# A change to a kernel

A Trainium2 kernel in Tile. Each change is traced through the code before it is run; then its result is given, and at the end why.

## The inputs

From the reference program:

~~~python
D_MODEL = 2048
BATCH = 1
SEQ = 256
DEPTH = 1
S5_WIDTH = D_MODEL // 2
S5_GROUP = 16
S5_GROUPS = S5_WIDTH // S5_GROUP
S5_STATE = 64
S5_DT_MIN = 0.001
S5_DT_MAX = 0.1
DN_HEADS = 8
DN_DK = 128
DN_DV = 128
DN_QK_WIDTH = DN_HEADS * DN_DK
DN_V_WIDTH = DN_HEADS * DN_DV
DN_CONV = 4
DN_CHUNK = 64
DN_DT_MIN = 0.001
DN_DT_MAX = 0.1
FFN_DIM = 5632
FFN_CONV = 3
NORM_EPS = 1e-6
OFF_U = S5_WIDTH
OFF_QKV = OFF_U + 2 * DN_QK_WIDTH + DN_V_WIDTH
OFF_Z = OFF_QKV + DN_V_WIDTH
OFF_BETA = OFF_Z + DN_HEADS
OFF_ALPHA = OFF_BETA + DN_HEADS
OFF_GS = OFF_ALPHA + D_MODEL
N_IN = OFF_GS + D_MODEL
SPLITS = [OFF_U, OFF_QKV, OFF_Z, OFF_BETA, OFF_ALPHA, OFF_GS]
HEAD_DIM_A = 64
HQ_A = 16
HKV_A = 4
GQA_GROUP = HQ_A // HKV_A
WINDOW = 128
ROPE_THETA = 10000.0
H_B = 4
DK_B = D_MODEL // 2 // H_B
DV_B = D_MODEL // H_B
GK_RANK = 16
GK_NORMALIZER = 16.0
CHUNK = 64
D_FF = ((8 * D_MODEL // 3 + 255) // 256) * 256
CONV_WIDTH = 3
EPS = 1e-6
Q_A = HQ_A * HEAD_DIM_A
QK_B = H_B * DK_B
def setup_inputs(seed=0):
    out = dict(first_inputs(seed))
    for name, value in second_inputs(seed + 1).items():
        if name != "x":
            out[name + "_2"] = value
    return out
def setup_inputs(seed=0):
    import zlib
    import numpy as np
    out = dict(_drawn_inputs(seed))
    spreads = {}
    factors = {'mix_norm_w': 3.919,
     's5_log_dt': 35.352,
     's5_a_re': 64.0,
     's5_a_im': 35.064,
     's5_b_re': 48.536,
     's5_b_im': 50.488,
     's5_c_re': 49.088,
     's5_c_im': 49.408,
     'dn_norm_w': 7.907,
     'ffn_norm_w': 3.538,
     'mix_norm_pre_2': 5.133,
     'mix_norm_post_2': 8.0,
     'attn_sinks_2': 64.0,
     'b_gk_2': 4.35,
     'gla_norm_2': 8.0,
     'ffn_norm_pre_2': 21.259,
     'ffn_norm_post_2': 34.486,
     'conv_b_2': 21.312}
    for name, (base, spread) in spreads.items():
        noise = np.random.default_rng([zlib.crc32(name.encode()), seed]).standard_normal(out[name].shape)
        drawn = base * np.exp(spread * noise) if base else spread * noise
        out[name] = jnp.asarray(drawn.astype(out[name].dtype))
    for name, factor in factors.items():
        out[name] = (out[name] * factor).astype(out[name].dtype)
    return out
~~~

## The kernel

This version passes the check below. Parts that the changes do not touch are left out, as marked.

~~~python
import numpy as np
import concourse.bass as bass
import concourse.tile as tile
from concourse import mybir
F32 = mybir.dt.float32
F32R = mybir.dt.float32r
I32 = mybir.dt.int32
A = mybir.AluOpType
AF = mybir.ActivationFunctionType
PSUM = bass.MemoryType.PSUM
DRAM = bass.MemoryType.DRAM
P = 128
L = 256
DM = 2048
KT = DM // P
EPS = 1e-6
NEG = -1.0e30
MAGIC = 12582912.0
PI2 = float(np.float32(6.2831849))
HALF_FF = 22
class Job:
    def __init__(self, name, kt, groups, form="F", k0=0):
        self.name, self.kt, self.groups, self.form, self.k0 = name, kt, groups, form, k0
def _pair(base, n):
    return [[base + 2 * i, base + 2 * i + 1] for i in range(n // 2)]
# ... lines 26 to 59 left out
SOURCE = {
# ... lines 61 to 73 left out
JOB_SRC = {j: s for s, js in SOURCE.items() for j in js}
def chunk_list(job):
    out = []
    for gi, g in enumerate(job.groups):
        step = 8 if len(g) == 2 else 16
        for k in range(0, job.kt, step):
            out.append((gi, k, min(step, job.kt - k)))
    return out
def pack_offsets():
    off, sizes = {}, {}
    for j in job_list():
        src = JOB_SRC[j.name]
        at = sizes.get(src, 0)
        for gi, k, nk in chunk_list(j):
            off[j.name, gi, k] = at
            at += P * nk * P * len(j.groups[gi])
        sizes[src] = at
    return off, sizes
QA_HEADS = [0, 4, 1, 5, 2, 6, 3, 7, 8, 12, 9, 13, 10, 14, 11, 15]
def tile_columns(src, w):
    if src == "w_in":
        pad = np.zeros((w.shape[0], P), w.dtype)
        pad[:, 0:8] = w[:, 5120:5128]
        pad[:, 32:40] = w[:, 5128:5136]
        return [w[:, :1024], pad, w[:, 1024:5120], w[:, 5136:]]
    if src == "w_in_2":
        pad = np.zeros((w.shape[0], P), w.dtype)
        pad[:, :16] = w[:, 5632:5648]
        qa = w[:, :1024].reshape(-1, 16, 64)[:, QA_HEADS].reshape(-1, 1024)
        return [qa, w[:, 1024:5632], pad, w[:, 5648:]]
    return [w]
# ... lines 105 to 125 left out
def cols(v):
    return np.ascontiguousarray(v.reshape(-1, P).T)
def taps(w):
    k, c = w.shape
    return w.reshape(k, c // P, P).transpose(2, 1, 0).reshape(P, -1)
def rows8(v):
    out = np.zeros((P, 1), v.dtype)
    out[:8, 0] = v
    return out
PV = [
# ... lines 136 to 139 left out
PV_OFF = {}
# ... lines 141 to 144 left out
PV_N = _n
def s5_state(v):
    return np.ascontiguousarray(v.reshape(32, P).T)
def s5_blocks(v):
    out = np.zeros((2, 64, 32, 2, 16), v.dtype)
    v = v.reshape(32, 2, 64, 16)
    for e in range(2):
        out[e, :, :, e, :] = v[:, e].transpose(1, 0, 2)
    return out.reshape(P, 1024)
def constants():
# ... lines 155 to 161 left out
    c0 = np.concatenate([c["ident"], c["ones"], z], 1)
    tri = np.where(i[:, None] <= i[None, :], 0.0, NEG)
    a = [tri, np.zeros((P, P))]
    for n in (16, 32, 64):
        bi, bj = i[:, None] // n, i[None, :] // n
        a.append(-((bi == bj + 1) & (bi % 2 == 1)).astype(np.float32))
    a.append(np.broadcast_to(2 * np.arange(P), (P, P)))
    ca = np.concatenate(a, 1).astype(np.float32)
    q, kk = i[:, None], i[None, :]
    m = [np.where(kk > q, 0.0, NEG), np.where(kk <= q, 0.0, NEG)]
    m.append(((q // 64 == kk // 64) & (q <= kk)).astype(np.float32))
# ... lines 173 to 180 left out
    inv = np.float32(10000.0) ** (-np.arange(0, 64, 2, dtype=np.float32) / np.float32(64))
    m.append(inv[i % 32][:, None])
    cb = np.concatenate(m, 1).astype(np.float32)
    return c0, ca, cb
C0_N = 272
CA_N = 768
CB_N = 769
def pieces(v, n):
    out = []
    for _ in range(n):
        m, e = np.frexp(v)
        p = float(np.ldexp(np.trunc(m * 4096), e - 12))
        out.append(p)
        v -= p
    return out, float(v)
class StopBuild(Exception):
    pass
class Kern:
    def __init__(self, tc, ap, taps=None, stop=None):
        self.tc, self.ap, self.nc = tc, ap, tc.nc
        self.taps, self.stop = taps or {}, stop
        self.V, self.S, self.G, self.T = self.nc.vector, self.nc.scalar, self.nc.gpsimd, self.nc.tensor
        self.off, _ = pack_offsets()
        self.jobs = {j.name: j for j in job_list()}
        self.bg = []
        self.rate = {}
        self.fg = []
        self.forced = {}
        self.pool_lo = 0
    def tt(self, out, a, b, op, eng=None):
        (eng or self.V).tensor_tensor(out=out, in0=a, in1=b, op=op)
    def ts(self, out, a, s1, op0, s2=None, op1=None, eng=None):
        kw = {} if op1 is None else dict(op1=op1)
        (eng or self.V).tensor_scalar(out=out, in0=a, scalar1=s1, scalar2=s2, op0=op0, **kw)
    def stt(self, out, a, s, b, op0, op1):
        self.V.scalar_tensor_tensor(out=out, in0=a, scalar=s, in1=b, op0=op0, op1=op1)
    def act(self, out, a, f, scale=1.0, bias=0.0, accum=None):
        kw = {} if accum is None else dict(accum_out=accum)
        self.S.activation(out, a, f, bias=bias, scale=scale, **kw)
    def dma(self, out, a):
        self.nc.sync.dma_start(out, a)
    def tap(self, name, t):
        if name in self.taps:
            self.dma(self.taps[name], t)
    def sbt(self, shape, dt=F32, tag=None, bufs=1, name=None):
        return self.sb.tile(shape, dt, tag=tag, bufs=bufs, name=name or tag)
    def bank(self, i):
        return self.banks[:, i]
    def pv(self, name, i=0, n=1):
        o, _ = PV_OFF[name]
        return self.pvt[:, o + i:o + i + n]
    def step(self):
        for lst in (self.fg, self.bg):
            for g in list(lst):
                try:
                    for _ in range(self.rate.get(id(g), 1)):
                        next(g)
                except StopIteration:
                    lst.remove(g)
    def finish(self, g, why):
        n = 0
        while g in self.bg or g in self.fg:
            self.step()
            n += 1
        if n:
            self.forced[why] = n
    def flush(self):
        while self.fg:
            for g in list(self.fg):
                try:
                    next(g)
                except StopIteration:
                    self.fg.remove(g)
    def spawn(self, g, rate=1):
        self.bg.append(g)
        self.rate[id(g)] = rate
        return g
    MOD_EVERY = {"up1a": 2, "dw1a": 3, "up1b": 2, "dw1b": 3, "qb": 2, "kb": 2, "vb": 2, "og": 2, "ga": 2, "gb": 2, "wba": 2, "wbb": 2}
    def plan(self, names):
# ... lines 260 to 262 left out
        for nm in names:
            j = self.jobs[nm]
            self.job_start[nm] = len(self.units)
            for ci, (gi, k, nk) in enumerate(chunk_list(j)):
                since += 1
                if (ci >= 4 or nm != "up1a") and mods < 96 and since >= self.MOD_EVERY.get(nm, 1 << 30):
                    self.units.append((len(self.chunks), None, 0, 0))
                    self.chunks.append((j, mods, None, 0, 0))
                    mods, since = mods + 1, 0
                nf = len(j.groups[gi])
# ... lines 273 to 279 left out
    def fetch(self, upto):
        while self.dma_at < min(upto, len(self.chunks)):
            j, gi, k, nk, nf = self.chunks[self.dma_at]
            n = nk * nf * P
            if k is None:
                t = self.sbt([P, DM], F32, "raw", self.RAWB, "raw")
                self.dma(t, self.ap["wmod"][gi * P:gi * P + P])
# ... lines 287 to 295 left out
    def split(self, upto):
        while self.split_at < min(upto, len(self.units)):
            u = self.split_at
            c, k, a, nk = self.units[u]
            self.fetch(c + self.RAWB)
            if k is None:
                r = self.raws[c]
                m = self.chunks[c][1]
# ... lines 304 to 317 left out
    def run(self, name, rhs, evac, ready=None):
        if name not in self.job_start:
            raise StopBuild
        j = self.jobs[name]
        u = self.job_start[name]
        T = self.T
        cur = None
        while u < len(self.units) and self.chunks[self.units[u][0]][0] is j:
            c, k, a, nk = self.units[u]
            if k is None:
                self.split(u + 1)
                u += 1
                continue
            _, gi, _, _, nf = self.chunks[c]
            self.split(u + self.HB - 1)
            if k == 0:
                cur = self.pmain.tile([P, 2, 512], F32, tag="main", bufs=2, name="main")
            hi, lo = self.his.pop(u), self.los.pop(u)
            w = nf * P
            st = 4 // nf
            for b in range(0, nk, st):
                if ready is not None:
                    while not ready(k + min(nk, b + st) - 1):
                        self.step()
                        self.forced[name] = self.forced.get(name, 0) + 1
                for kk in range(b, min(nk, b + st)):
                    x = rhs(k + kk)
                    first, last = k + kk == 0, k + kk == j.kt - 1
                    if j.form == "F":
                        for f in range(nf):
                            s = slice(kk * w + f * P, kk * w + f * P + P)
                            T.matmul(cur[:, f, :], hi[:, s], x, start=first, stop=False)
                            T.matmul(cur[:, f, 0:L], lo[:, s], x[:, 0:L], start=False, stop=last)
                    else:
                        s = slice(kk * w, kk * w + w)
                        for h in range(2):
                            xh, xl = x[:, h * P:h * P + P], x[:, L + h * P:L + h * P + P]
                            T.matmul(cur[:, h, :w], xh, hi[:, s], start=first, stop=False)
                            T.matmul(cur[:, h, :w], xh, lo[:, s], start=False, stop=False)
                            T.matmul(cur[:, h, :w], xl, hi[:, s], start=False, stop=last)
                self.step()
            u += 1
            if k + nk == j.kt:
                self.fg.append(evac(gi, cur))
    def halves(self, ps, nf=2, out=None):
        lo = self.sbt([P, 2, L], F32, "evlo", 1, "evlo")
        out = self.sbt([P, 2, L], F32, "ev", 3, "ev") if out is None else out
        self.S.copy(lo[:, :nf], ps[:, :nf, L:])
        self.tt(out[:, :nf], ps[:, :nf, :L], lo[:, :nf], A.add)
        return out
    def rsqrt(self, y, x, t):
        self.ts(t.bitcast(I32), x.bitcast(I32), 1, A.logical_shift_right)
        self.ts(y.bitcast(I32), t.bitcast(I32), -1.0, A.mult, 1597463007.0, A.add)
        self.ts(x, x, -0.5, A.mult)
        for _ in range(4):
            self.tt(t, y, y, A.mult)
            self.tt(t, t, x, A.mult)
            self.stt(y, t, 1.5, y, A.add, A.mult)
    def roundn(self, out, a, m=MAGIC, eng=None):
        self.ts(out, a, m, A.add, m, A.subtract, eng)
    def exp(self, out, x, n, t):
# ... lines 379 to 389 left out
        self.stt(out, t, 1.0, x, A.add, A.mult)
    def turns(self, th, tmp, hi=None):
        c, rest = pieces(1.0 / (2.0 * np.pi), 2)
        h, l, p, r, acc = tmp[:5]
# ... lines 394 to 396 left out
        self.stt(acc, th, rest, acc, A.mult, A.add)
        first = True
        for a, k in ((l, c[0]), (h, c[1]), (h, c[0])):
            self.ts(p, a, k, A.mult)
            self.roundn(r, p)
            self.tt(p, p, r, A.subtract)
            if hi is not None:
                self.roundn(r, p, 192.0)
                self.tt(p, p, r, A.subtract)
                if first:
                    self.ts(hi, r, 0.0, A.add)
                else:
                    self.tt(hi, hi, r, A.add)
                first = False
            self.tt(acc, acc, p, A.add)
            yield
        if hi is not None:
            self.roundn(r, hi)
            self.tt(hi, hi, r, A.subtract)
# ... lines 416 to 419 left out
    def token_rows(self, bank, col, acc, n=1):
        for h in range(2):
            self.T.matmul(bank[:, col + h:col + h + 1], acc[:, h * P:h * P + P], self.ones[:, 0:1], start=True, stop=True)
    def spread(self, bank, at, r, dg):
        for h in range(2):
            self.ts(dg[:, h], self.ident, r[:, h:h + 1], A.mult)
        for h in range(2):
            self.T.matmul(bank[:, at + h * P:at + h * P + P], self.ones, dg[:, h], start=True, stop=True)
    def build(self, ctx):
        tc, ap = self.tc, self.ap
        self.RAWB, self.HB = 3, 4
        self.sb = ctx.enter_context(tc.tile_pool(name="sb", bufs=1))
        self.pmain = ctx.enter_context(tc.tile_pool(name="pmain", bufs=2, space=PSUM))
        self.pbg = ctx.enter_context(tc.tile_pool(name="pbg", bufs=1, space=PSUM))
        self.banks = self.pbg.tile([P, 4, 512], F32, name="banks")
        self.dr = ctx.enter_context(tc.tile_pool(name="dr", bufs=1, space=DRAM))
# ... lines 436 to 454 left out
    def dram(self, name, shape):
        return self.dr.tile(shape, F32, tag=name, name=name, bufs=1)
    def xrhs(self, k):
        return self.xs[:, k, :]
    def square_into(self, acc, x, sq, first, scale=None):
        n = x.shape[1]
        G = self.G
        for i in range(n):
            if first and i == 0:
                self.tt(acc, x[:, i], x[:, i], A.mult, G)
            else:
                self.tt(sq[:, i], x[:, i], x[:, i], A.mult, G)
                self.tt(acc, acc, sq[:, i], A.add, G)
    def split_scaled(self, k, x, w):
        hi, lo = self.xs[:, k, 0:L], self.xs[:, k, L:]
        self.act(hi, x, AF.Copy, scale=w)
        self.stt(lo, x, w, hi.bitcast(F32), A.mult, A.subtract)
    def split_into(self, dst, x, scale=1.0):
        hi, lo = dst[:, 0:L], dst[:, L:]
        self.act(hi, x, AF.Copy, scale=scale)
        if scale == 1.0:
            self.tt(lo, x, hi.bitcast(F32), A.subtract)
        else:
            self.stt(lo, x, scale, hi.bitcast(F32), A.mult, A.subtract)
    def rms_rows(self, bank, acc):
        self.token_rows(bank, 0, acc)
        self.rms_finish(bank[:, 0:2], bank)
    def rms_finish(self, sums, bank):
        sm = self.sm
        self.ts(sm[:, 0:2], sums, 1.0 / DM, A.mult, EPS, A.add)
        self.rsqrt(sm[:, 2:4], sm[:, 0:2], sm[:, 4:6])
        dg = self.sbt([P, 2, P], F32, "dg")
        self.spread(bank, 256, sm[:, 2:4], dg)
        self.S.copy(self.R, bank[:, 256:512])
    def rbc(self, n):
        return self.R.unsqueeze(1).to_broadcast([P, n, L])
    def block1(self):
        ap = self.ap
        V, S, G, T = self.V, self.S, self.G, self.T
        self.big = self.sbt([P, 11264], F32, "big")
        self.X = self.sbt([P, 4096], F32, "X")
        self.ys32 = self.sbt([P, 4096], F32, "ysp")
        self.small = self.sbt([P, 2048], F32, "small")
        self.tmp = self.sbt([P, 3584], F32, "tmp")
        self.pc = self.sbt([P, CB_N], F32, "pc")
        x = self.big[:, 0:4096].rearrange("p (k t) -> p k t", t=L)
        self.dma(x[:, 0:2], ap["x"][:, 0:2])
        self.dma(x[:, 2:4], ap["x"][:, 2:4])
        self.fetch(1)
        self.dma(x[:, 4:8], ap["x"][:, 4:8])
        self.dma(x[:, 8:16], ap["x"][:, 8:16])
        self.c0_load()
        self.fetch(2)
        sq = self.tmp[:, 0:2048].rearrange("p (k t) -> p k t", t=L)
        bk = [self.bank(2), self.bank(3)]
        for k in range(KT):
            self.split_scaled(k, x[:, k], self.pv("mixw", k))
            s = sq[:, k % 8]
            self.tt(s, x[:, k], x[:, k], A.mult, G if k % 2 else None)
            for h in range(2):
                T.matmul(bk[h][:, 0:1], s[:, h * P:h * P + P], self.ones[:, 0:1], start=k == 0, stop=k == KT - 1)
        self.dma(self.pc[:, 0:CA_N], ap["ca"])
        self.rms_finish(self.banks[:, 2:4, 0], self.bank(1))
        self.u = self.X[:, 0:2048].rearrange("p (k t) -> p k t", t=L)
        self.z = self.X[:, 2048:4096].rearrange("p (k t) -> p k t", t=L)
        self.qkv = self.big[:, 0:6144].rearrange("p (k t) -> p k t", t=L)
        self.ba = self.sbt([P, L], F32, "dg", name="ba")
        self.d_gs = self.dram("d_gs", [8, P, 512])
        self.d_z = self.dram("d_z", [4, P, 512])
        self.d_gdn = self.dram("d_gdn", [8, P, 512])
        self.d_m1 = self.dram("d_m1", [16, P, L])
        self.u_done = 0
        s5 = self.spawn(self.s5_task())
        self.run("u", self.xrhs, self.ev_u)
        self.run("ba", self.xrhs, self.ev_ba)
        for i, nm in enumerate("qkv"):
            self.run(nm, self.xrhs, lambda g, ps, i=i: self.ev_qkv(8 * i + 2 * g, ps))
        self.run("z", self.xrhs, self.ev_z)
        self.run("gs", self.xrhs, lambda g, ps: self.ev_gate(self.d_gs, g, ps, 1.0))
        self.finish(s5, "s5")
        self.flush()
        ysp = self.sbt([P, 8, 512], F32R, "ysp", name="ysp")
        for k in range(8):
            y = self.u[:, k]
            self.act(y, y, AF.Gelu)
            self.split_into(ysp[:, k], y)
        if "y_s5" in self.taps:
            self.tap("y_s5", self.u)
        self.small = self.sbt([P, 2048], F32, "small")
        dn = self.spawn(self.dn_task(), 2)
        self.run("glu", lambda k: ysp[:, k], self.ev_glu)
        self.run("gdn", self.xrhs, lambda g, ps: self.ev_gate(self.d_gdn, g, ps, 2.0))
        self.finish(dn, "dn")
        self.flush()
        ydn = self.sbt([P, 8, 512], F32R, "ysp", name="ydn")
        for k in range(8):
            self.split_into(ydn[:, k], self.qkv[:, k])
        self.tap("y_dn", self.qkv[:, 0:8])
        self.merge_load(0)
        self.run("dnp", lambda k: ydn[:, k], self.ev_dnp)
        self.flush()
        x = self.X.rearrange("p (k t) -> p k t", t=L)
        for i in range(4):
            self.dma(x[:, 4 * i:4 * i + 4], ap["x"][:, 4 * i:4 * i + 4])
        self.x = x
        self.sc = self.sbt([P, DM], F32, "small", name="sc")
        self.dma(self.sc, bass.AP(ap["c"].tensor, 0, [[0, P], [1, DM]]))
        self.act(self.sc, self.sc, AF.Silu)
        self.run("wout", self.xrhs, self.ev_wout)
        self.flush()
        self.tap("x_mid", self.x)
        self.rms_rows(self.bank(3), self.acc[0])
        for k in range(KT):
            self.split_scaled(k, x[:, k], self.pv("ffnw", k))
        self.ffn("1")
    def ev_u(self, g, ps):
        raw = self.halves(ps)
        yield
        self.tt(self.u[:, 2 * g:2 * g + 2], raw, self.rbc(2), A.mult, self.G)
        self.u_done = g + 1
    def ev_ba(self, g, ps):
        raw = self.halves(ps, 1)
        yield
        self.tt(self.ba, raw[:, 0], self.R, A.mult, self.G)
    def ev_qkv(self, t, ps):
        raw = self.halves(ps)
        yield
        self.tt(raw, raw, self.rbc(2), A.mult, self.G)
        yield
        yield
        for i in range(2):
            self.act(self.qkv[:, t + i], raw[:, i], AF.Copy, scale=self.pv("dnconv", 4 * (t + i) + 3))
        yield
        for i in range(2):
            o = self.qkv[:, t + i]
            for s in (1, 2, 3):
                self.stt(o[:, s:], raw[:, i, :L - s], self.pv("dnconv", 4 * (t + i) + 3 - s), o[:, s:], A.mult, A.add)
            yield
        yield
        self.act(self.qkv[:, t:t + 2], self.qkv[:, t:t + 2], AF.Silu)
    def ev_z(self, g, ps):
        raw = self.halves(ps)
        yield
        self.tt(raw, raw, self.rbc(2), A.mult, self.G)
        yield
        yield
        self.act(raw, raw, AF.Silu)
        yield
        yield
        self.dma(self.d_z[g], raw)
    def ev_gate(self, dst, g, ps, c):
        raw = self.halves(ps)
        yield
        self.tt(raw, raw, self.rbc(2), A.mult, self.G)
        yield
        yield
        self.act(raw, raw, AF.Tanh, scale=0.5)
        yield
        self.ts(raw, raw, c, A.mult, c, A.add, self.G)
        yield
        yield
        self.dma(dst[g], raw)
    def ev_glu(self, f, ps):
        gl = self.tmp[:, 3072 + L * (f % 2):3072 + L * (f % 2) + L]
        self.dma(gl, self.d_gs[f // 2][:, L * (f % 2):L * (f % 2) + L])
        raw = self.halves(ps)
        yield
        self.act(raw[:, 1], raw[:, 1], AF.Tanh, scale=0.5)
        yield
        self.stt(raw[:, 0], raw[:, 1], 1.0, raw[:, 0], A.add, A.mult)
        yield
        self.tt(raw[:, 0], raw[:, 0], gl, A.mult, self.G)
        yield
        self.dma(self.d_m1[f], raw[:, 0])
    def merge_load(self, g):
        b = 1024 * (g % 2)
        t = self.tmp[:, b:b + 1024].rearrange("p (a k t) -> p a k t", a=2, t=L)
        self.dma(t[:, 0], self.d_gdn[g].rearrange("p (k t) -> p k t", t=L))
        self.dma(t[:, 1], self.d_m1[2 * g:2 * g + 2].rearrange("k p t -> p k t"))
        self.ml = getattr(self, "ml", {})
        self.ml[g] = t
    def ev_dnp(self, g, ps):
        if g < 7:
            self.merge_load(g + 1)
        t = self.ml.pop(g)
        raw = self.halves(ps)
        yield
        self.tt(raw, raw, t[:, 0], A.mult, self.G)
        yield
        self.tt(raw, raw, t[:, 1], A.add, self.G)
        yield
        yield
        for i in range(2):
            self.split_into(self.xs[:, 2 * g + i], raw[:, i], 0.25)
    def ev_wout(self, g, ps):
        raw = self.halves(ps)
        yield
        x = self.x[:, 2 * g:2 * g + 2]
        self.tt(x, x, raw, A.add)
        yield
        sq = self.tmp[:, 0:512].rearrange("p (k t) -> p k t", t=L)
        self.square_into(self.acc[0], x, sq, g == 0)
    def s5_task(self):
        ap, V, S, G, T = self.ap, self.V, self.S, self.G, self.T
        sp = self.small[:, 0:1280].rearrange("p (a n) -> p a n", n=32)
        c = [sp[:, i] for i in range(40)]
        tmp = self.tmp
# ... lines 662 to 680 left out
        self.tt(fl, li, dt, A.mult)
        yield from self.turns(fl, c[10:15], fh)
        e, k, sg, ph, p2, a = c[10:16]
        self.tt(e, fh, fl, A.add)
# ... lines 685 to 726 left out
        def b3(x):
            return x.rearrange("p (s n) -> p s n", n=32)
        def wcol(x):
            return x.unsqueeze(2).to_broadcast([P, 32, 32])
# ... lines 731 to 736 left out
        def cmul(o, o2, x, y, p, q, op, op2):
            self.tt(o, x, p, A.mult, G)
            self.tt(t3, y, q, A.mult)
            yield
            self.tt(o, o, t3, op, G)
            yield
            self.tt(o2, y, p, A.mult, G)
            self.tt(t3, x, q, A.mult)
            yield
            self.tt(o2, o2, t3, op2, G)
            yield
        yield from cmul(w0, w1, br, bi, crb, cib, A.subtract, A.add)
        yield from cmul(v0, v1, w0, w1, arb, aib, A.subtract, A.add)
        yield from cmul(c2, c3, c0, c1, arb, aib, A.add, A.subtract)
        mag2 = c[23]
        self.tt(mag2, mag, mag, A.mult)
# ... lines 753 to 770 left out
        def tables(j):
# ... lines 772 to 788 left out
            self.act(cs, r, AF.Sin, scale=-PI2, bias=half_pi)
        yield from tables(0)
        for j in range(8):
            while self.u_done <= j // 2:
                yield
            cs, sn = (cs0, sn0) if j % 2 == 0 else (cs1, sn1)
# ... lines 795 to 802 left out
                            T.matmul(o, bt[at:at + 32, j % 4, w], ue[at:at + 32, x], start=x == 0, stop=x == 1)
                yield
                pr, pi = self.banks[:, 0:2, 0:P], self.banks[:, 0:2, P:L]
                s = slice(2 * hf, 2 * hf + 2)
                for o, x, y in ((t1, pr, cs), (t2, pi, sn), (t3, pi, cs), (t4, pr, sn)):
                    self.tt(o[:, s], x, y[:, s], A.mult)
                yield
            self.tt(t1, t1, t2, A.add, G)
            self.tt(t3, t3, t4, A.subtract, G)
            yield
            if j < 7:
                nxt = tables(j + 1)
                next(nxt)
                yield
            for t in (t1, t3):
                for i in range(4):
                    m = mag2[:, 4 * j + i:4 * j + i + 1]
                    V.tensor_tensor_scan(t[:, i], m.to_broadcast([P, P]), t[:, i], 0.0, A.mult, A.add)
                yield
            if j < 7:
                next(nxt)
            self.tt(t2, t1, cs, A.mult)
            self.tt(t1, t1, sn, A.mult)
            yield
            self.stt(t4, t3, -1.0, sn, A.mult, A.mult)
            self.tt(t3, t3, cs, A.mult)
            yield
            yb = self.bank(2)
            terms = ((t2, 0), (t4, 0), (t1, 1), (t3, 1))
            for i in range(4):
                s = slice(32 * i, 32 * i + 32)
                T.matmul(yb[s, 0:P], direct[:, j, s], ue[:, 0], start=True, stop=False)
            for n, (t, w) in enumerate(terms):
                for i in range(4):
                    T.matmul(yb[32 * i:32 * i + 32, 1:P], cmat[:, 2 + w, 4 * j + i], t[:, i, 0:P - 1], start=False, stop=n == 3)
            for n, (t, w) in enumerate(terms):
                for i in range(4):
                    T.matmul(yb[32 * i:32 * i + 32, P:L], cmat[:, w, 4 * j + i], t[:, i], start=n == 0, stop=n == 3)
            if j < 7:
                for _ in nxt:
                    yield
            yield
            self.stt(ue, ue, self.pv("s5d", j), yb[:, 0:L].rearrange("p (e m) -> p e m", e=2), A.mult, A.add)
    def dn_task(self):
        V, S, G, T = self.V, self.S, self.G, self.T
        sm, tmp, big = self.small, self.tmp, self.big
        row = sm[0:8]
        beta, ax, tr, g0 = (row[:, L * i:L * i + L] for i in range(4))
        g1 = row[:, 1024:1152]
        rqk, bk = row[:, 1152:1664], row[:, 1664:1920]
        rq, rk = rqk[:, 0:L], rqk[:, L:]
        tokc = sm[:, 1920:1968].rearrange("p (a h) -> p a h", h=8)
        mask = self.pc[:, 0:256]
        lvl = [self.pc[:, 256 + P * i:384 + P * i] for i in range(3)]
        LT = big[:, 6144:7680].rearrange("p (h n) -> p h n", n=384)
        AT = big[:, 7680:9216].rearrange("p (h n) -> p h n", n=384)
        TD = big[:, 9216:10240].rearrange("p (h n) -> p h n", n=P)
        TT = big[:, 10240:11264].rearrange("p (h n) -> p h n", n=P)
        q, k, v = (self.qkv[:, 8 * i:8 * i + 8] for i in range(3))
        def sel(h):
            return self.ident[0:8, h:h + 1].to_broadcast([8, P])
        def pick(h):
            return self.pick[:, 7 - h:15 - h]
        for i in range(4):
            self.dma(self.z[:, 2 * i:2 * i + 2], self.d_z[i].rearrange("p (k t) -> p k t", t=L))
        self.act(beta, self.ba[0:8], AF.Tanh, scale=0.5)
        S.copy(ax, self.ba[32:40])
        yield
        self.ts(beta, beta, 0.5, A.mult, 0.5, A.add)
        self.ts(ax, ax, self.pv("dtb")[0:8], A.add)
        yield
        ea = sm[0:8, 1968:1969]
        self.act(tr, ax, AF.Abs)
        self.act(tr, tr, AF.Exp, scale=-1.0)
        self.act(ea, self.pv("alog")[0:8], AF.Exp)
        yield
        self.ts(tr, tr, 1.0, A.add)
        yield
        self.act(tr, tr, AF.Ln)
        yield
        self.stt(ax, ax, 0.0, tr, A.max, A.add)
        self.ts(ax, ax, ea, A.mult, -1.0, A.mult)
        one = self.ones[0:8, 0:1]
        V.tensor_tensor_scan(g0, one.to_broadcast([8, L]), ax, 0.0, A.mult, A.add)
        V.tensor_tensor_scan(g1, one.to_broadcast([8, P]), ax[:, P:], 0.0, A.mult, A.add)
        bs = self.bank(3)
        for i, x in enumerate((q, k)):
            for h in range(8):
                sq = tmp[:, L * (h % 2):L * (h % 2) + L]
                self.act(sq, x[:, h], AF.Square)
                yield
                T.matmul(bs[0:8, L * i:L * i + L], pick(h), sq, start=h == 0, stop=h == 7)
        yield
        x8, t8 = tmp[0:8, 512:1024], tmp[0:8, 1024:1536]
        self.ts(x8, bs[0:8, :], EPS, A.add)
        self.rsqrt(rqk, x8, t8)
        self.ts(rq, rq, float(P ** -0.5), A.mult)
        yield
        self.tt(bk, beta, rk, A.mult)
        yield
        bt = self.bank(2)
        for i, x in enumerate((rk[:, 0:P], rk[:, P:], g0[:, 0:P], g1, beta[:, 0:P], beta[:, P:])):
            T.transpose(bt[:, 8 * i:8 * i + 8], x, self.ident[0:8, 0:8])
        yield
        self.V.tensor_copy(tokc, bt[:, 0:48].rearrange("p (a h) -> p a h", h=8))
        d_lt = self.dram("d_lt", [P, 1536])
        d_t = self.dram("d_t", [64, 256])
        d_tt = self.dram("d_tt", [64, 256])
        ex = [tmp[:, 1536 + 384 * i:1920 + 384 * i] for i in range(2)]
        Lb, Tb, TTb, pr = (sm[0:64, L * i:L * i + L] for i in (4, 5, 6, 7))
# ... lines 913 to 916 left out
        def dview(t):
            return t if isinstance(t, bass.AP) else t[:]
        for B in range(2):
            for hb in range(4):
                h = 4 * B + hb
                R, Bb, Kb, Qb = (self.bank(i) for i in range(4))
                T.matmul(R[:, 0:L], sel(h), g0, start=True, stop=True)
                T.matmul(R[:, L:384], sel(h), g1, start=True, stop=True)
                T.matmul(Bb[:, 0:L], sel(h), bk, start=True, stop=True)
                T.matmul(Bb[:, L:], sel(h), rq, start=True, stop=True)
                for o, x in ((Kb, k), (Qb, q)):
                    T.matmul(o[:, 0:L], k[:, h, 0:P], x[:, h], start=True, stop=True)
                    T.matmul(o[:, L:384], k[:, h, P:], x[:, h, P:], start=True, stop=True)
                yield
                e = ex[hb % 2]
# ... lines 932 to 988 left out
            Y = [tmp[:, 0:512], tmp[:, 512:1024]]
            Y = [y.rearrange("p (h n) -> p h n", n=P) for y in Y]
            for li in range(3):
                by = [self.bank(0), self.bank(1)]
                for qd in range(2):
                    for i in range(4):
                        n = 4 * qd + i
                        T.matmul(by[qd][:, P * i:P * i + P], LT[:, n // 2, L * (n % 2):L * (n % 2) + P], TD[:, n], start=True, stop=True)
                yield
                bd = [None, None]
                for qd in range(2):
                    m = lvl[li].unsqueeze(1).to_broadcast([P, 4, P])
                    self.tt(Y[qd], by[qd].rearrange("p (h n) -> p h n", n=P), m, A.mult)
                    yield
                    bd[qd] = [self.bank(2 - 2 * qd), self.bank(3 - 2 * qd)]
                    for i in range(4):
                        n = 4 * qd + i
                        if li < 2:
                            T.matmul(bd[qd][0][:, P * i:P * i + P], TT[:, n], Y[qd][:, i], start=True, stop=True)
                        T.matmul(bd[qd][1][:, P * i:P * i + P], Y[qd][:, i], TT[:, n], start=True, stop=True)
                yield
                for qd in range(2):
                    for x, D in zip(bd[qd], (TD, TT)):
                        if D is TD and li == 2:
                            continue
                        d = D[:, 4 * qd:4 * qd + 4]
                        self.tt(d, d, x.rearrange("p (h n) -> p h n", n=P), A.add)
                        yield
            vb = v[:, 4 * B:4 * B + 4]
            vh = [vb[:, :, P * i:P * i + P] for i in range(2)]
            bx = self.bank(0)
            b4 = bx.rearrange("p (h n) -> p h n", n=P)
            for hb in range(4):
                T.matmul(b4[:, hb], TT[:, 2 * hb], vh[0][:, hb], start=True, stop=True)
            yield
            S.copy(vh[0], b4)
            yield
            bx = self.bank(1)
            b4 = bx.rearrange("p (h n) -> p h n", n=P)
            for hb in range(4):
                T.matmul(b4[:, hb], LT[:, hb, P:L], vh[0][:, hb], start=True, stop=True)
            yield
            self.tt(vh[1], vh[1], b4, A.subtract)
            yield
            bx = self.bank(0)
            b4 = bx.rearrange("p (h n) -> p h n", n=P)
            for hb in range(4):
                T.matmul(b4[:, hb], TT[:, 2 * hb + 1], vh[1][:, hb], start=True, stop=True)
            yield
            S.copy(vh[1], b4)
            yield
            bs = self.bank(3)
            for pr2 in range(2):
                bo = self.bank(1 + pr2).rearrange("p (h t) -> p h t", t=L)
                for i in range(2):
                    hb = 2 * pr2 + i
                    T.matmul(bo[:, i], vh[0][:, hb], AT[:, hb, 0:L], start=True, stop=False)
                    T.matmul(bo[:, i, P:], vh[1][:, hb], AT[:, hb, L:], start=False, stop=True)
                yield
                o = q[:, 4 * B + 2 * pr2:4 * B + 2 * pr2 + 2]
                sq = tmp[:, 512 * pr2:512 * pr2 + 512].rearrange("p (h t) -> p h t", t=L)
                self.act(sq, bo, AF.Square)
                S.copy(o, bo)
                yield
                for i in range(2):
                    hb = 2 * pr2 + i
                    T.matmul(bs[0:8, 0:L], pick(hb), sq[:, i], start=hb == 0, stop=hb == 3)
            yield
            x8, t8, r8 = tmp[0:8, 1024:1280], tmp[0:8, 1280:1536], row[:, 1152:1408] if B else ax
            r8 = ax
            self.ts(x8, bs[0:8, 0:L], 1.0 / P, A.mult, EPS, A.add)
            self.rsqrt(r8, x8, t8)
            yield
            yield
            for pr2 in range(2):
                br = self.bank(pr2).rearrange("p (h t) -> p h t", t=L)
                for i in range(2):
                    T.matmul(br[:, i], sel(2 * pr2 + i), r8, start=True, stop=True)
                yield
                a = 4 * B + 2 * pr2
                o = q[:, a:a + 2]
                self.stt(o, o, self.pv("dnnorm"), self.z[:, a:a + 2], A.mult, A.mult)
                yield
                self.tt(o, o, br, A.mult)
                yield
    def ffn(self, b):
        for h in "ab":
            act = self.sbt([P, HALF_FF, 512], F32R, "big", name="act" + b + h)
            done = set()
            self.run("up" + b + h, self.xrhs, lambda g, ps: self.ev_up(b, 22 * (h == "b") + g, g, act, done, ps))
            self.run("dw" + b + h, lambda k: act[:, k], lambda g, ps: self.ev_down(b + h, g, ps), lambda k: k in done)
        self.flush()
    def ev_up(self, b, f, i, act, done, ps):
        raw = self.halves(ps)
        yield
        if b == "1":
            self.tt(raw, raw, self.rbc(2), A.mult, self.G)
# ... lines 1086 to 1127 left out
    def shift_split(self, x, a, r, sh):
        for k in range(KT):
            t = self.tmp[:, L * (k % 4):L * (k % 4) + L]
            hi, lo = self.xs[:, k, 0:L], self.xs[:, k, L:]
            self.stt(t, x[:, k], a[:, k:k + 1], r, A.mult, A.mult)
            self.act(hi, t, AF.Identity, bias=sh[:, k:k + 1])
            self.stt(lo, t, sh[:, k:k + 1], hi.bitcast(F32), A.add, A.subtract)
    def modulation(self, i):
        assert self.mods >= 16 * i + 16, (self.mods, i)
        m = self.mod[:, 16 * i:16 * i + 16]
        self.tt(m, m, self.pv("bmod", 16 * i, 16), A.add)
        return m
    def block2(self):
        ap = self.ap
        V, S, G, T = self.V, self.S, self.G, self.T
# ... lines 1143 to 1166 left out
        def residual():
            for k in range(KT):
                self.stt(self.x[:, k], self.x[:, k], self.pv("finw", k), br[:, L:], A.mult, A.mult)
                if k % 4 == 3:
                    yield
            self.tap("x1", self.x)
            self.dma(d_x, self.X)
        self.fg.append(residual())
# ... lines 1175 to 1192 left out
        self.run("va", self.xrhs, lambda g, ps: self.ev_tokens(self.va, ps))
        self.flush()
        at = self.spawn(self.attention_task())
        self.run("gk", self.xrhs, self.ev_gk)
        self.run("qb", self.xrhs, lambda g, ps: self.ev_plain(self.qb[:, 2 * g:2 * g + 2], ps))
        self.run("kb", self.xrhs, lambda g, ps: self.ev_plain(self.kb[:, 2 * g:2 * g + 2], ps))
        self.run("vb", self.xrhs, lambda g, ps: self.ev_tokens(self.vb[:, :, L * g:L * g + L], ps))
        self.run("og", self.xrhs, self.ev_og)
        self.finish(at, "attention")
        gla = self.spawn(self.gla_task())
        self.run("ga", self.xrhs, lambda g, ps: self.ev_gate2(self.d_ga, g, ps))
        self.run("gb", self.xrhs, lambda g, ps: self.ev_gate2(self.d_gb, g, ps))
        self.flush()
        self.load(0, [self.d_ga])
        self.run("wba", lambda k: self.ya[:, k], self.ev_wba)
        self.finish(gla, "gla")
        self.flush()
        if "y_gla" in self.taps:
            y = self.taps["y_gla"].rearrange("p (k t) -> p k t", t=L)
            for k in range(KT):
                self.dma(y[:, k], self.ob(k))
# ... lines 1214 to 1216 left out
        self.run("wbb", self.xrhs, self.ev_wbb)
        self.flush()
        for k in range(KT):
            self.split_into(self.xs[:, k], self.x[:, k], 0.5)
        x1 = three(big[:, 0:4096])
        self.dma(big[:, 0:4096], d_x)
        self.run("wout2", self.xrhs, self.ev_wout2)
        self.flush()
        g1 = self.modulation(2)
        sh2, sc2 = self.modulation(3), self.modulation(4)
# ... lines 1227 to 1239 left out
        self.shift_split(x1, a2, self.R, sh2)
        self.tap("x2", big[:, 0:4096])
        self.dma(d_x, big[:, 0:4096])
        self.ffn("2")
# ... lines 1244 to 1249 left out
        for k in range(KT):
            self.stt(self.x[:, k], self.x[:, k], gw[:, k:k + 1], self.R, A.mult, A.mult)
            self.tt(x2[:, k], x2[:, k], self.x[:, k], A.add, G if k % 3 == 2 else None)
            if k % 4 == 3:
                self.dma(ap["out"][:, k - 3:k + 1], x2[:, k - 3:k + 1])
    def ob(self, k):
        h, t = divmod(k, 4)
        return (self.qb if t < 2 else self.kb)[:, 2 * h + t % 2]
    def ev_plain(self, out, ps):
        self.halves(ps, out=out)
        return
        yield
    def ev_tokens(self, out, ps):
        self.S.copy(out, ps[:, :, 0:L])
        return
        yield
    def ev_gk(self, g, ps):
        raw = self.halves(ps, 1)
        yield
        self.G.tensor_copy(self.gklr, raw[0:16, 0])
    def ev_og(self, g, ps):
        raw = self.halves(ps)
        yield
        t = self.tmp[:, 1536 + 512 * (g % 2):2048 + 512 * (g % 2)].rearrange("p (k t) -> p k t", t=L)
        self.act(t, raw, AF.Tanh, scale=0.5)
        yield
        self.stt(t, t, 1.0, raw, A.add, A.mult)
        yield
        self.dma(self.d_og[g], t)
    def ev_gate2(self, dst, g, ps):
        raw = self.halves(ps)
        yield
        self.act(raw, raw, AF.Tanh, scale=0.5)
        yield
        self.ts(raw, raw, 1.0, A.mult, 1.0, A.add, self.G)
        yield
        yield
        self.dma(dst[g], raw)
    def load(self, g, srcs):
        b = 1536 + 1024 * (g % 2)
        t = self.tmp[:, b:b + 512 * len(srcs)].rearrange("p (a k t) -> p a k t", a=len(srcs), t=L)
        for i, s in enumerate(srcs):
            self.dma(t[:, i], s[g].rearrange("p (k t) -> p k t", t=L))
        self.ml = getattr(self, "ml", {})
        self.ml[g] = t
    def ev_wba(self, g, ps):
        if g < 7:
            self.load(g + 1, [self.d_ga])
        t = self.ml.pop(g)
        raw = self.halves(ps)
        yield
        self.tt(raw, raw, t[:, 0], A.mult, self.G)
        yield
        yield
        self.dma(self.d_m2[g], raw)
    def ev_wbb(self, g, ps):
        if g < 7:
            self.load(g + 1, [self.d_gb, self.d_m2])
        t = self.ml.pop(g)
        raw = self.halves(ps)
        yield
        self.tt(raw, raw, t[:, 0], A.mult, self.G)
        yield
        self.tt(self.x[:, 2 * g:2 * g + 2], raw, t[:, 1], A.add, self.G)
    def ev_wout2(self, g, ps):
        x = self.x[:, 2 * g:2 * g + 2]
        self.halves(ps, out=x)
        yield
        sq = self.tmp[:, 0:512].rearrange("p (k t) -> p k t", t=L)
        self.square_into(self.acc[0], x, sq, g == 0)
    def attention_task(self):
        V, S, G, T = self.V, self.S, self.G, self.T
# ... lines 1322 to 1332 left out
        yield
        yield from self.turns(th, w)
        half_pi = self.sm[:, 10:11]
        V.memset(half_pi, float(np.pi / 2))
# ... lines 1337 to 1342 left out
        for x in [self.ka] + [self.qa[:, 2 * i:2 * i + 2] for i in range(4)]:
            bk = self.bank(0).rearrange("p (k t) -> p k t", t=L)
            for i in range(2):
                T.matmul(bk[:, i], swap, x[:, i], start=True, stop=True)
            yield
            self.tt(tt, bk, snb, A.mult)
# ... lines 1349 to 1352 left out
            yield
        self.tap("qa", X[:, 0:2048])
        sm = self.sbt([P, 24], F32, "asm")
        for t in range(8):
# ... lines 1357 to 1360 left out
            for e in range(2):
                s = slice(64 * e, 64 * e + 64)
                T.matmul(bs[e][:, 0:P], self.qa[s, t, 0:P], self.ka[s, kt, 0:P], start=True, stop=True)
                T.matmul(bs[e][:, P:384], self.qa[s, t, P:], self.ka[s, kt], start=True, stop=True)
            yield
            m, nm, den, es = (sm[:, 4 * i:4 * i + 4] for i in range(4))
# ... lines 1367 to 1395 left out
            for e in range(2):
                s = slice(64 * e, 64 * e + 64)
                v = slice(64 * (2 * kt + e), 64 * (2 * kt + e) + 64)
                T.matmul(bo[s, 0:L], self.va[:, 0, v], pt[e][:, 0:L], start=True, stop=False)
                T.matmul(bo[s, P:L], self.va[:, 1, v], pt[e][:, L:384], start=False, stop=True)
            yield
            self.split_into(self.ya[:, t], bo[:, 0:L])
            yield
    def gla_task(self):
        V, S, G, T = self.V, self.S, self.G, self.T
# ... lines 1406 to 1409 left out
        for i in range(4):
            bk = self.bank(i % 2).rearrange("p (k t) -> p k t", t=L)
            for n in range(2):
                t = 2 * i + n
                T.matmul(bk[:, n], self.wgk[:, P * t:P * t + P], self.gklr, start=True, stop=True)
            yield
            for n in range(2):
# ... lines 1417 to 1443 left out
        AT = [X[:, 2560 + 384 * i:2944 + 384 * i] for i in range(2)]
# ... lines 1445 to 1450 left out
        for h in range(4):
# ... lines 1452 to 1507 left out
            for t in range(4):
                o = bo[t // 2][:, L * (t % 2):L * (t % 2) + L]
                v = slice(512 * h + P * t, 512 * h + P * t + P)
                T.matmul(o, self.vb[:, 0, v], a[:, 0:L], start=True, stop=False)
                T.matmul(o[:, P:], self.vb[:, 1, v], a[:, L:], start=False, stop=True)
                if t % 2:
                    yield
# ... lines 1515 to 1534 left out
            for i in range(2):
                T.matmul(bn[:, L + P * i:L + P * i + P], self.ones, dg[:, i], start=True, stop=True)
            for i, o in enumerate((q, k)):
                for n in range(2):
# ... lines 1539 to 1544 left out
def arrays(inp):
# ... lines 1546 to 1550 left out
    vec = {
        "mixw": cols(g["mix_norm_w"][0]), "ffnw": cols(g["ffn_norm_w"][0]), "finw": cols(g["final_norm_w"]),
        "dnconv": taps(g["dn_conv_w"][0]), "dnnorm": cols(g["dn_norm_w"][0]), "conv1": taps(g["ffn_conv_w"][0]),
        "s5d": cols(g["s5_d"][0]), "alog": rows8(g["dn_a_log"][0]), "dtb": rows8(g["dn_dt_bias"][0]),
        "bmod": cols(g["b_mod_2"][0]), "mixpre": cols(g["mix_norm_pre_2"][0]), "mixpost": cols(g["mix_norm_post_2"][0]),
        "ffnpre": cols(g["ffn_norm_pre_2"][0]), "ffnpost": cols(g["ffn_norm_post_2"][0]),
        "bgk": cols(g["b_gk_2"][0]), "glan": cols(g["gla_norm_2"][0]), "conv2": taps(g["conv_w_2"][0]),
        "convb": cols(g["conv_b_2"][0]), "sinks": np.broadcast_to(g["attn_sinks_2"][0][QA_HEADS], (P, 16)),
    }
    out["pv"] = np.concatenate([vec[n] for n, _ in PV], 1)
    assert out["pv"].shape[1] == PV_N
    out["c0"], out["ca"], out["cb"] = constants()
    rep = np.broadcast_to(g["s5_log_dt"][0][:, None], (64, 64))
    out["s5p"] = np.concatenate([s5_state(rep), s5_state(g["s5_a_re"][0]), s5_state(g["s5_a_im"][0])], 1)
    out["s5b"] = np.concatenate([s5_blocks(g["s5_b_re"][0]), s5_blocks(g["s5_b_im"][0])], 1)
# ... lines 1566 to 1571 left out
def kernel(**inputs):
# ... lines 1573 to 1577 left out
    for name, a in arrays(inputs).items():
        feed["in_" + name] = a
        ap[name] = nc.dram_tensor("in_" + name, a.shape, mybir.dt.from_np(a.dtype), kind="ExternalInput").ap()
    ap["out"] = nc.dram_tensor("out_y", (P, KT, L), F32, kind="ExternalOutput").ap()
# ... lines 1582 to 1588 left out
~~~

## The check

Each version is built for the chip and then run in the instruction-level simulator with its race detector on. The run must end, and the outputs must be finite and agree with the reference within bounds. A version can fail by a data race, a semaphore race, a deadlock, NaN or inf, wrong values, a read of memory that it has not written, or a refusal by the build. The simulator fills memory that was never written with NaN and refuses most reads of bytes that still belong to an earlier tile. Tile gives a tile its slot at its first write; tiles of one tag take their slots in the order in which the code first writes them, while other ready work may be reordered; a deadlock over slots is found when the kernel is built.

## Change 1, to the kernel above

~~~diff
--- before.py
+++ after.py
@@ -524,27 +524,33 @@
         self.d_gdn = self.dram("d_gdn", [8, P, 512])
         self.d_m1 = self.dram("d_m1", [16, P, L])
         self.u_done = 0
-        s5 = self.spawn(self.s5_task())
+        s5, dn = self.s5_task(), None
+        def mixers():
+            yield from s5
+            self.s5_done = True
+            self.tap("y_s5", self.u)
+            while self.qkv_done < 12:
+                yield
+            yield from self.dn_task()
+        self.s5_done, self.qkv_done = False, 0
+        mix = self.spawn(mixers(), 2)
         self.run("u", self.xrhs, self.ev_u)
         self.run("ba", self.xrhs, self.ev_ba)
         for i, nm in enumerate("qkv"):
             self.run(nm, self.xrhs, lambda g, ps, i=i: self.ev_qkv(8 * i + 2 * g, ps))
         self.run("z", self.xrhs, self.ev_z)
         self.run("gs", self.xrhs, lambda g, ps: self.ev_gate(self.d_gs, g, ps, 1.0))
-        self.finish(s5, "s5")
-        self.flush()
+        while not self.s5_done:
+            self.step()
+            self.forced["s5"] = self.forced.get("s5", 0) + 1
         ysp = self.sbt([P, 8, 512], F32R, "ysp", name="ysp")
         for k in range(8):
             y = self.u[:, k]
             self.act(y, y, AF.Gelu)
             self.split_into(ysp[:, k], y)
-        if "y_s5" in self.taps:
-            self.tap("y_s5", self.u)
-        self.small = self.sbt([P, 2048], F32, "small")
-        dn = self.spawn(self.dn_task(), 2)
         self.run("glu", lambda k: ysp[:, k], self.ev_glu)
         self.run("gdn", self.xrhs, lambda g, ps: self.ev_gate(self.d_gdn, g, ps, 2.0))
-        self.finish(dn, "dn")
+        self.finish(mix, "dn")
         self.flush()
         ydn = self.sbt([P, 8, 512], F32R, "ysp", name="ydn")
         for k in range(8):
@@ -592,6 +598,7 @@
             yield
         yield
         self.act(self.qkv[:, t:t + 2], self.qkv[:, t:t + 2], AF.Silu)
+        self.qkv_done += 1
     def ev_z(self, g, ps):
         raw = self.halves(ps)
         yield
@@ -845,6 +852,7 @@
             self.stt(ue, ue, self.pv("s5d", j), yb[:, 0:L].rearrange("p (e m) -> p e m", e=2), A.mult, A.add)
     def dn_task(self):
         V, S, G, T = self.V, self.S, self.G, self.T
+        self.small = self.sbt([P, 2048], F32, "small")
         sm, tmp, big = self.small, self.tmp, self.big
         row = sm[0:8]
         beta, ax, tr, g0 = (row[:, L * i:L * i + L] for i in range(4))
~~~

### Trace

1. The hunks, in order.
 - block1, start: `s5_task()` is wrapped in `mixers()`, spawned at rate 2. It runs s5, sets `s5_done`, taps `self.u`, waits for `qkv_done` 12, then runs `dn_task()`.
 - block1, after "gs": `finish(s5)` and `flush()` are replaced by a loop on `s5_done`. The old `self.small` allocation and the dn spawn go away.
 - block1, after "gdn": `finish(mix, "dn")`.
 - `ev_qkv`: `self.qkv_done += 1` after the Silu.
 - `dn_task`: allocates tag "small" (8 KiB per partition, bufs 1) at its start.
 - Buffers whose order can move: small, tmp, big, X (u and z halves), ba, qkv, ysp, `d_z`, `d_gs`, banks 0..3.

2. Driver mechanics. `step()` goes through `fg` first, then `bg`, and calls `next(g)` `self.rate.get(id(g), 1)` times. `mix` therefore gets two nexts per step. `run` calls `self.step()` once per inner block, with `st = 4 // nf`. With nf=2 a block covers 2 k-tiles, so a group with kt=16 gives 8 steps, whether its units hold 4 or 8 k-tiles. An evacuation is appended to `fg` only after its group's last step.

3. Step counts. The u range is 8 tiles, so 4 groups and 32 steps. "ba" has one group with nf=1: st=4 and 4 steps, reaching 36. q, k and v have 4 groups each (`8 * i + 2 * g` over 24 tiles), so 96 steps, reaching 132. "z" has 4 groups (`d_z` is [4, P, 512]), steps 133 to 164. "gs" has 8 groups, steps 165 to 228. `job_list` and `plan` are partly left out; the counts rest on destination shapes. Modulation units come no earlier than "up1a", because `MOD_EVERY` has no entry for these jobs.

4. When does `qkv_done` reach 12? `ev_qkv` has yields after halves, after the multiply, one more, after the Copy activations, two in the tap loop and one before the Silu: 7, so the 8th next completes it. The last v group appends after step 132, so its eighth next falls at step 140. The count is 4 per job over 3 jobs, exactly 12, so the wait ends. `fg` runs before `bg`, so `mix` sees 12 in step 140 if s5 is done.

5. When does s5 end? Part of its body is left out. The printed loop has, per j: 4 yields in the two half passes, 1 after the subtract, 1 after `next(nxt)`, 2 for the scans, 2 for products, some from the rest of `tables`, and 1 before the final stt. That is about 11 plus a few, so roughly 90 to 120 over 8 trips. The prologue has 12 in three `cmul` calls, a few in `turns`, and an unseen number. By step 140 `mix` has had 280 nexts. The `u_done` wait needs at most group 3, evacuated near step 34. For s5 to outlast step 140, the prologue would need about 160 yields; its printed parts show nothing near that.

6. First next of `dn_task`. It allocates small, then issues:
 `self.dma(self.z[:, 2 * i:2 * i + 2], self.d_z[i].rearrange(...))` for i in 0..3, before its first yield. Who writes `d_z`? Only `ev_z`, by `self.dma(self.d_z[g], raw)`. That statement follows five yields: one after halves, two after the multiply, two after the Silu. It runs on the sixth next.

7. `ev_z` placed on the step axis. z group 0 ends with step 140 and is appended after it, so its store is emitted at step 146. Group 1 is appended after 148 and stores at 154, group 2 at 162, group 3 after 164 and stores at 170. At step 140 none of the four stores exists in the program. Does anything in `mixers` close this? Its only conditions are the end of s5 and `while self.qkv_done < 12`; neither counts z groups.

8. Could a longer s5 hide it? All stores precede the load only if `dn_task` starts at or after step 170 (an `ev_z` in `fg` precedes `mix` in one step). That needs s5 to consume about 340 nexts, more than 200 of them outside the printed j loop. In the old code the same order was given by the removed block: `self.flush()` before `self.spawn(self.dn_task(), 2)` drained every `ev_z`. That guard is gone with the hunk.

9. Can Tile's dependency tracking repair it? Dependencies follow the order in which accesses are traced. A load traced first has no earlier writer to wait for; the later store becomes a write after read. The load therefore takes bytes of `d_z` that nobody has written. The tile `d_z` comes from a DRAM pool and has had no first write at all at step 140.

10. Small. s5's views `sp` come from the old small tile. `yield from s5` completes before `dn_task` writes the new one, so the last access of the old tile is traced before the first write of the new. The single slot can turn over.

11. ysp. `self.ys32` holds tag "ysp" until s5 ends; the new `ysp` is first written after `s5_done`. The printed `dn_task` names sm, tmp, big, pc, qkv, z and ba, not ys32. This closes in the printed lines.

12. Region u against dn. Gelu works on `self.u`, X columns 0..2047; dn writes `self.z`, columns 2048..4095. They are disjoint. The tap of u is traced before Gelu, so its values are the intended ones.

13. tmp and evacuations. `ev_glu` uses tmp 3072..3583. Printed dn uses go to 1536 plus 768, that is 2304. `ev_z`, `ev_gate` and `ev_qkv` use ev tiles. No overlap is printed.

14. ba. `ev_ba` completes near step 38, ahead of `self.act(beta, self.ba[0:8], ...)`. The qkv tiles are complete by the count in step 4. big columns from 6144 are past qkv's 0..6143, and s5's use of them, if any, is over.

15. Banks. s5 and dn run one after the other inside one generator, so banks 0..3 are never shared between open groups. Main matmuls use the `pmain` tiles.

16. Weighing. The only fault found is the `d_z` load traced ahead of its stores. It is a matter of program order, so no schedule escapes it once s5 ends by step 140, and some store is missing unless s5 lasts to about step 170. The Trainium skill does not say how such a read is reported; by the check's terms it is a read of memory never written. NaN reaching `self.z` would be the later sign of the same fault. The forecast is that the version fails on that read.

Verdict before the run: it reads memory that it has not written, or goes out of bounds (chance of passing: 5 in 100).

### Result

The version produced NaN or inf.

~~~text
NonfiniteError: d_z_197 has 65536 nan elements, 100%
~~~

## Trying a fix

Steps 6 to 9 found it. The message's 65536 elements are 128 x 512, one of the four `d_z` groups, NaN throughout because its load in `dn_task` is traced before the store in `ev_z`. The wait in `mixers` must also count four z stores.

~~~diff
--- before.py
+++ after.py
@@ -530,8 +530,8 @@
             self.s5_done = True
             self.tap("y_s5", self.u)
-            while self.qkv_done < 12:
+            while self.qkv_done < 12 or self.z_done < 4:
                 yield
             yield from self.dn_task()
-        self.s5_done, self.qkv_done = False, 0
+        self.s5_done, self.qkv_done, self.z_done = False, 0, 0
         mix = self.spawn(mixers(), 2)
         self.run("u", self.xrhs, self.ev_u)
@@ -610,4 +610,5 @@
         yield
         self.dma(self.d_z[g], raw)
+        self.z_done += 1
     def ev_gate(self, dst, g, ps, c):
         raw = self.halves(ps)
~~~

`z_done` rises only after a group's store is traced and reaches 4 near step 170, so all four loads follow their writers and the wait must end. The `d_gs` loads in `ev_glu` come long after their stores, and no new tile is added. The remaining risk is that left-out lines of `dn_task` use the u half of X or tag "ysp", since it now starts before the Gelu. The printed views name neither, so a pass is likely. Chance of passing: 77 in 100.

The patched version passed the check.

The pass confirms that counting the z stores closes the fault; the patched version was not run on a chip. The patch cures it but adds more order than needed: all of `dn_task` waits until about step 170, though in the printed lines of `dn_task`, some of which are left out, `self.z` is first used in the `dnnorm` product. So the cause's "must also count" is too strong: by the printed lines, moving only the loads behind the count, ahead of that product, would also do.

## Why change 1 failed

Dependencies follow the order in which accesses are traced, a rule of the language, so a load traced ahead of its store gets none; the NaN is the check's fill.

Before the change, `dn_task` was spawned only after `self.run("z", ...)`, `self.run("gs", ...)` and `self.flush()`.

A chip would be harmed (not run): by the code, the loads would fetch old DRAM bytes, and `self.z` scales the output.

The trace in hindsight. The cause was reached, but the predicted kind of failure was not the one reported. Steps 6 and 7 decided it; they hold.

Step 8 is false in "`self.flush()` before `self.spawn(self.dn_task(), 2)` drained every `ev_z`": the last `ev_z` ends at step 170 and "gs" runs to 228, so the spawn's place after the runs already gave the order.

Step 16 is false in "NaN reaching `self.z` would be the later sign": the message names the DRAM tile itself, and the report was NaN.

Steps 3 and 5 rested on left-out lines. The result settles step 5's doubt: s5 ended before all z stores had been emitted. Step 1 listed `d_gs`, which no later step followed.

To carry over. When a background generator is started earlier, list every tile it reads that other code writes, in DRAM or on the chip, and compare the step that emits each read with the step that emits its write. A counter of one producer (`qkv_done`) does not by itself guard what another writes (`ev_z`), unless the program order puts that write earlier, as it does for `ev_ba`.
